# A change to a kernel

A Trainium2 kernel in raw Bass. Each change is traced through the code before it is run; then its result is given, and at the end why.

## The inputs

From the reference program:

~~~python
D_MODEL = 1024
BATCH = 1
SEQ = 1024
DEPTH = 2
GRID_W = 64
HEAD_DIM = 64
N_BRANCH = 4
BRANCH_W = 256
Q_BLOCK = 128
ROPE_THETA = 10000.0
EPS = 1e-6
NEG_INF = -1e30
MLA_HEADS = 4
MLA_Q_LORA = 256
MLA_KV_LORA = 128
MLA_NOPE = 64
MLA_ROPE = 32
MLA_V = 64
GQA_HEADS = 4
GQA_KV_HEADS = 2
DIL_PATTERNS = ((128, 1), (512, 4), (2048, 16))
DIL_GROUPS = 3
DIL_HEADS = 4
WIN_HEADS = 4
WIN_KV_HEADS = 2
WIN_HALF = 128
WIN_BLOCK = 128
T5_BUCKETS = 32
T5_MAX_DIST = 1024
T5_HEADS = DIL_GROUPS * DIL_HEADS + WIN_HEADS
IN_WIDTHS = (
    MLA_Q_LORA, MLA_KV_LORA, MLA_ROPE,
    GQA_HEADS * HEAD_DIM, GQA_KV_HEADS * HEAD_DIM, GQA_KV_HEADS * HEAD_DIM,
    DIL_GROUPS * DIL_HEADS * HEAD_DIM, DIL_GROUPS * DIL_HEADS * HEAD_DIM, DIL_GROUPS * DIL_HEADS * HEAD_DIM,
    WIN_HEADS * HEAD_DIM, WIN_KV_HEADS * HEAD_DIM, WIN_KV_HEADS * HEAD_DIM,
    N_BRANCH * BRANCH_W,
    N_BRANCH * D_MODEL,
)
IN_WIDTH = sum(IN_WIDTHS)
_drawn_inputs = setup_inputs
def setup_inputs(seed: int = 0) -> dict:
    key = jax.random.key(seed)
    ks = jax.random.split(key, 16)
    f32 = jnp.float32
    def nrm(k, shape, scale):
        return jax.random.normal(k, shape, f32) * scale
    def gain(k, shape):
        return 1.0 + 0.05 * jax.random.normal(k, shape, f32)
    return {
        "x": nrm(ks[0], (BATCH, SEQ, D_MODEL), 1.0),
        "norm_g": gain(ks[1], (DEPTH, D_MODEL)),
        "w_in": nrm(ks[2], (DEPTH, D_MODEL, IN_WIDTH), D_MODEL ** -0.5),
        "mla_q_norm_g": gain(ks[3], (DEPTH, MLA_Q_LORA)),
        "mla_kv_norm_g": gain(ks[4], (DEPTH, MLA_KV_LORA)),
        "w_mla_q_up": nrm(ks[5], (DEPTH, MLA_Q_LORA, MLA_HEADS * (MLA_NOPE + MLA_ROPE)), MLA_Q_LORA ** -0.5),
        "w_mla_kv_up": nrm(ks[6], (DEPTH, MLA_KV_LORA, MLA_HEADS * (MLA_NOPE + MLA_V)), MLA_KV_LORA ** -0.5),
        "gqa_q_norm_g": gain(ks[7], (DEPTH, HEAD_DIM)),
        "gqa_k_norm_g": gain(ks[8], (DEPTH, HEAD_DIM)),
        "win_sink": nrm(ks[9], (DEPTH, WIN_HEADS), 0.5),
        "t5_table": nrm(ks[10], (T5_BUCKETS, T5_HEADS), 0.2),
        "w_branch": nrm(ks[11], (DEPTH, N_BRANCH, BRANCH_W, D_MODEL), BRANCH_W ** -0.5),
        "w_out": nrm(ks[12], (DEPTH, D_MODEL, D_MODEL), D_MODEL ** -0.5),
        "final_norm_g": gain(ks[13], (D_MODEL,)),
    }
def setup_inputs(seed=0):
    import zlib
    import numpy as np
    out = dict(_drawn_inputs(seed))
    spreads = {}
    factors = {'norm_g': 6.371,
     'mla_q_norm_g': 8.0,
     'mla_kv_norm_g': 8.0,
     'gqa_q_norm_g': 8.0,
     'gqa_k_norm_g': 8.0,
     'win_sink': 8.0,
     't5_table': 4.069}
    for name, (base, spread) in spreads.items():
        noise = np.random.default_rng([zlib.crc32(name.encode()), seed]).standard_normal(out[name].shape)
        drawn = base * np.exp(spread * noise) if base else spread * noise
        out[name] = jnp.asarray(drawn.astype(out[name].dtype))
    for name, factor in factors.items():
        out[name] = (out[name] * factor).astype(out[name].dtype)
    return out
~~~

## The kernel

This version passes the check below. Parts that the changes do not touch are left out, as marked.

~~~python
from contextlib import ExitStack
import numpy as np
import concourse.bass as bass
from concourse import mybir
F32 = mybir.dt.float32
F32R = mybir.dt.float32r
ALU = mybir.AluOpType
ACT = mybir.ActivationFunctionType
AX = mybir.AxisListType
P = 128
S = 1024
D = 1024
DEPTH = 2
ST = S // P
KC = D // P
HALF = 512
NB = 4
BW = 256
BC = BW // P
HD = 64
HEADS = 4
# ... lines 22 to 54 left out
def shape_constants():
# ... lines 56 to 58 left out
    for kind, ((half, dilation), stride) in enumerate(zip(PATTERNS + ((WIN, 1),), STRIDES + (1,))):
        onehot[t5_bucket(off * stride), kind, np.arange(TOEP)] = 1.0
        seen = (off * stride % dilation == 0) & (np.abs(off * stride) <= half * dilation)
# ... lines 62 to 82 left out
    def inc(self, ins, sem, n=1):
        ins.then_inc(sem, n)
        self.total[sem] = self.total.get(sem, 0) + n
# ... lines 86 to 93 left out
def build(nc, x, norm_g, w_in, q_norm_g, kv_norm_g, w_q_up, w_kv_up, gqa_q_g, gqa_k_g, win_sink,
          t5_table, w_branch, w_out, final_g, c_onehot, c_mask, c_rope_a, c_rope_b, c_ident,
          out):
    with ExitStack() as ctx:
# ... lines 98 to 160 left out
        yn = rows_buf[:, 0:2 * BW].rearrange("p (b c) -> p b c", b=2)
# ... lines 162 to 211 left out
        ps = ctx.enter_context(nc.psum_tensor("ps", [P, 8, HALF], F32))
# ... lines 213 to 229 left out
        w_hi = sem("w_hi")
        w_split = sem("w_split")
# ... lines 232 to 259 left out
        stack_twice = sem("stack_twice")
        stack_rest = sem("stack_rest")
# ... lines 262 to 269 left out
        o_freed_dve = sem("o_freed_dve")
# ... lines 271 to 296 left out
        mid_sems = raw_in + x_in + [w_hi, w_split, tok_used, xh_set, xl_set]
# ... lines 298 to 305 left out
        tiles = []
# ... lines 307 to 319 left out
        units = []
        o_counts = {"dve": 0, "act": 0}
        def unit(q, k, bias, chunks, who, **more):
# ... lines 323 to 326 left out
            bank = ps[:, s % 2 * w:(s % 2 + 1) * w, :].rearrange("p b n -> p (b n)")
# ... lines 328 to 340 left out
        branches = []
        for n in range(NB):
# ... lines 343 to 358 left out
                b["passes"].append(dict(tiles=t, units=(u0, len(units))))
# ... lines 360 to 368 left out
                b["passes"].append(dict(tiles=t, units=(u0, len(units))))
            elif n == 2:
                for g, r in enumerate(STRIDES):
                    L = S // r
                    table_g = bias_mid if g == 1 else biasb
                    for hp in range(2):
# ... lines 375 to 382 left out
                        place = {w[:2]: i for i, w in enumerate(windows)}
# ... lines 384 to 403 left out
                        b["passes"].append(dict(tiles=t, units=(u0, len(units)), g=g, hp=hp, windows=windows))
# ... lines 405 to 419 left out
                b["passes"].append(dict(tiles=t, units=(u0, len(units)), windows=[(0, P * j, P) for j in range(ST)]))
# ... lines 421 to 448 left out
        def plan_units(u0, u1, y_by_tile, passes=()):
# ... lines 450 to 463 left out
        def dense_steps(b):
# ... lines 465 to 470 left out
            def tiles_of(s):
                count, more = divmod(s + 1 - u0, HEADS * at_once)
                return range((count - 1) * at_once, count * at_once) if begun(s) and more == 0 else range(0)
# ... lines 474 to 508 left out
        fill_bank, fill_freed_at = [], []
        tile_used_at = {}
        merges = toks = silus = copies = rests = 0
        fill_kind, fill_copy = [], []
        for b in branches:
# ... lines 514 to 516 left out
            for p in steps:
                tt = b["gate_tiles"] if p is b else p["tiles"]
                p["gate_fill" if p is b else "fill"] = len(fill_bank)
                for j, t in enumerate(tt):
                    for _ in range(2):
# ... lines 522 to 526 left out
                        kind = "gate" if p is b else ("kqv"[j] if n == 2 else "kqqv"[j])
# ... lines 528 to 553 left out
        def stack_at(p, kind, j, e):
            if "g" in p:
                if kind == "q":
                    return cq_stack[p["hp"]][:, e, :], cq_stack[p["hp"]][:, e, :]
                return ck_stack[p["hp"]][e][:, 0, :], ck_stack[p["hp"]][e][:, 1, :]
            if kind == "q":
                return bq_stack[:, 2 * e + j - 1, :], bq_stack[:, 2 * e + j - 1, :]
            return bk_stack[:, e, 0, :], bk_stack[:, e, 1, :]
        def fill_tokens(p, half):
            if "g" not in p:
                return lambda a: a[:, half * HALF:(half + 1) * HALF], lambda bank: bank
            r = STRIDES[p["g"]]
            w = HALF // r
            return (lambda a: a.rearrange("p (c l) -> p l c", c=r)[:, half * w:(half + 1) * w, :],
                    lambda bank: bank.rearrange("p (l c) -> p l c", c=r))
# ... lines 569 to 578 left out
        def _(sp):
# ... lines 580 to 589 left out
            with sp.Fori(0, DEPTH) as l:
# ... lines 591 to 601 left out
                def load_tile(t):
                    source, parts, branch, kk = tiles[t]
                    if t >= 2:
                        sp.wait_ge(w_split, t - 1)
# ... lines 606 to 618 left out
                for t in branches[0]["tok_tiles"][:2]:
# ... lines 620 to 630 left out
                for t in branches[0]["tok_tiles"][2:]:
# ... lines 632 to 640 left out
                for b in branches[:2]:
                    for t in b["gate_tiles"] + (branches[1]["tok_tiles"] if b["n"] == 0 else []) + b["merge_tiles"]:
                        load_tile(t)
                dilated, windowed = branches[2:]
# ... lines 645 to 650 left out
                for i, p in enumerate(dil_passes):
# ... lines 652 to 654 left out
                    for t in p["tiles"]:
                        load_tile(t)
                windowed_tiles = windowed["passes"][0]["tiles"] + windowed["gate_tiles"]
# ... lines 658 to 684 left out
        def _(pe):
            pe.wait_ge(consts_in, 16 * 3)
            pe.wait_ge(table_negated, 1)
            for kind in range(4):
                pe.matmul(ps[0:HEADS, kind, :], table[:, kind * HEADS:(kind + 1) * HEADS], onehot[:, kind, :],
                          start=True, stop=True).then_inc(toep_made, 1)
            pe.wait_ge(fold_set, 1)
            with pe.Fori(0, DEPTH) as l:
# ... lines 693 to 701 left out
                def by_channel(dst, t, half, ks=range(KC), act=None):
                    toks = slice(half * HALF, (half + 1) * HALF)
# ... lines 704 to 712 left out
                def wait_fill(f):
                    if fill_bank[f] in fill_bank[:f]:
                        before = f - 1 - fill_bank[:f][::-1].index(fill_bank[f])
                        pe.wait_ge(*fill_freed_at[before])
                def fill(f, t, half):
                    wait_fill(f)
                    inc(by_channel(ps[:, fill_bank[f], :], t, half), fill_ready)
                def one_product(dst, t, half, m, ks=range(KC), act=None):
                    i, form = divmod(m, 3)
                    k = ks[i]
                    toks = slice(half * HALF, (half + 1) * HALF)
# ... lines 724 to 727 left out
                def fills_part(f0, tt, m0, m1):
                    for m in range(m0, min(m1, 2 * len(tt) * FILL_MMS)):
                        j, i = divmod(m, FILL_MMS)
                        t, f = tt[j // 2], f0 + j
                        if i == 0:
                            pe.wait_ge(w_split, t + 1)
# ... lines 734 to 737 left out
                def value_transposes(p, v):
                    g, idx, rows = p["v_groups"][v]
                    if v == 0:
                        pe.wait_ge(*fill_freed_at[p["fill"] + (5 if "g" in p else 7)])
                    wait_tbank(pe, g)
                    for i, wi in enumerate(idx):
                        ins = pe.transpose(ps[0:rows, 4 + g % 2, i * P:(i + 1) * P],
                                           window_tokens(p["windows"][wi], STRIDES[p["g"]] if "g" in p else 1),
                                           ident[:, :])
                    inc(ins, t_ready)
                def wait_operands(p):
# ... lines 749 to 754 stand in the diff
                    mms = 3 * WSLOT
                    for m in range(m0, m1):
                        h, i = divmod(m, mms)
                        t = branches[2]["merge_tiles"][h // 2]
                        count = 4 * KC + h
                        if i == 0:
                            pe.wait_ge(w_split, t + 1)
                            if h:
                                pe.wait_ge(sig_set, count)
                        if i == FILL_MMS and h:
                            pe.wait_ge(mg_done, count)
# ... lines 766 to 771 left out
                def tok_step(t, kk, st, bank, w):
                    toks = slice(st * P, (st + 1) * P)
                    dst = ps[:, bank, 0:w]
# ... lines 775 to 782 left out
                def tok_product(tt, w, enter, ready, banks=range(ST), ahead=0, kks_ahead=2):
                    for kk, t in enumerate(tt):
                        pe.wait_ge(w_split, t + 1)
# ... lines 786 to 792 left out
                tok_a = branches[0]["tok_tiles"]
                for st in range(ST):
                    if st >= ST - AHEAD:
                        ahead = st - (ST - AHEAD)
                        pe.wait_ge(xl_set, ahead + 1)
                        for kk in range(2):
                            pe.wait_ge(w_split, tok_a[kk] + 1)
# ... lines 800 to 808 left out
                def logits(s):
                    u = units[s]
                    for c in range(0, u["k"].shape[1], HALF):
                        w = min(HALF, u["k"].shape[1] - c)
                        rest = u.get("k_rest")
                        dst = u["product_at"][:, c:c + w]
                        ins = pe.matmul(dst, u["q"], u["k"][:, c:c + w], start=True, stop=rest is None)
                        if rest is not None:
                            ins = pe.matmul(dst, u["q"], rest[:, c:c + w], start=False, stop=True)
                    inc(ins, lg_ready)
                def transposes(s):
                    pe.wait_ge(exp_done, s + 1)
                    for g, chunks in units[s]["groups"]:
                        wait_tbank(pe, g)
                        for i, (m, c0, _) in enumerate(chunks):
# ... lines 824 to 826 left out
                def values(s, u0):
                    nonlocal pg
                    u = units[s]
                    if s - 2 >= u0:
                        v = units[s - 2]
                        pe.wait_ge(o_freed_dve if v["who"] == "dve" else o_freed_act, v["o_count"])
                    n, total = 0, len(u["chunks"])
                    for g, chunks in u["groups"]:
                        who, count = tgroups[g]
                        pe.wait_ge(t_freed_dve if who == "dve" else t_freed_act, count)
                        for i, (m, _, v) in enumerate(chunks):
# ... lines 838 to 842 left out
                def merge_gate_ahead(b, i):
                    t = b["merge_tiles"][i // 2]
                    pe.wait_ge(w_split, t + 1)
                    inc(by_channel(ps[:, i, :], t, i % 2), gates_ahead)
                def transposes_part(s, part):
                    pe.wait_ge(exp_done, s + 1)
                    g, chunks = units[s]["groups"][part]
                    wait_tbank(pe, g)
                    for i, (m, c0, _) in enumerate(chunks):
                        ins = pe.transpose(ps[0:m, 4 + g % 2, i * P:(i + 1) * P],
                                           units[s]["prob"][:, c0:c0 + m], ident[:, :])
                    inc(ins, t_ready)
                def dense_attention(b):
# ... lines 856 to 861 stand in the diff
                            logits(s)
                        if paired(s - 4):
                            pair = (s - 4) // 2
                            pe.wait_ge(pair_emptied, pair + 1)
# ... lines 866 to 874 stand in the diff
                            u = units[s - 3]
                            if begun(s - 7):
                                pe.wait_ge(o_freed_dve, units[s - 7]["o_count"])
                            pe.wait_ge(t_freed_dve, tgroups[u["groups"][-1][0]][1])
                            for j, (_, _, v) in enumerate(u["chunks"]):
                                for rest in range(2):
                                    ins = pe.matmul(u["product"], v, pair_probs((s - 3) // 2, rest, j),
                                                    start=j == 0 and rest == 0, stop=j == ST - 1 and rest == 1)
                            inc(ins, pair_ready)
                        if begun(s - 1):
                            transposes_part(s - 1, 0)
                        if 0 <= s - u1 < 4:
                            i = s - u1
                            pe.wait_ge(exp_done, u1)
                            if b["n"] == 0:
                                pe.wait_ge(w_split, branches[1]["tok_tiles"][0] + 1)
                                tok_step(branches[1]["tok_tiles"][0], 0, i, i, HALF)
                            else:
                                merge_gate_ahead(b, i)
                    for v in units[u1 - 2:u1]:
                        pe.wait_ge(o_freed_dve, v["o_count"])
                def y_transposes(g, y):
                    wait_tbank(pe, g)
                    for c in range(BC):
                        ins = pe.transpose(ps[:, 4 + g % 2, c * P:(c + 1) * P], y[:, c * P:(c + 1) * P], ident[:, :])
                    inc(ins, t_ready)
# ... lines 901 to 906 left out
                for b in branches:
# ... lines 908 to 913 left out
                    for i, t in enumerate(b["gate_tiles"] if n == 1 else []):
                        pe.wait_ge(w_split, t + 1)
                        for half in range(2):
                            pe.wait_ge(mg_done, merged - 3 + 2 * i + half)
                            fill(f + 2 * i + half, t, half)
                    if n == 3:
                        for j, t in enumerate(p["tiles"][:3]):
                            pe.wait_ge(w_split, t + 1)
                            for half in range(2):
                                fill(p["fill"] + 2 * j + half, t, half)
                        for st in range(ST):
                            pe.wait_ge(yn_set, st // 4 + 1)
                            y_transposes(branches[2]["y"][st], yc[:, st // 4, st % 4, :])
                    f = p["fill"]
                    for j, t in enumerate(p["tiles"]):
                        if n == 3 and j < 3:
                            continue
                        pe.wait_ge(w_split, t + 1)
                        for half in range(2):
                            if n == 2 and j < 2:
                                pe.wait_ge(mg_done, merged - 3 + 2 * j + half)
                            fill(f + 2 * j + half, t, half)
                    if n == 3:
                        for i, t in enumerate(b["gate_tiles"]):
                            pe.wait_ge(w_split, t + 1)
                            for half in range(2):
                                fill(b["gate_fill"] + 2 * i + half, t, half)
# ... lines 941 to 979 left out
                    if n < 2:
# ... lines 981 to 984 left out
                        pe.wait_ge(*fill_freed_at[p["fill_end"] - 1])
# ... lines 986 to 994 left out
                    if n >= 2:
                        for s in range(u0, u1 + ly):
# ... lines 997 to 1009 left out
                            if n == 2 and s < u1:
                                if i < len(b["passes"][k]["v_groups"]):
                                    value_transposes(b["passes"][k], i)
                                if k + 1 < len(b["passes"]):
                                    after = b["passes"][k + 1]
                                    fills_part(after["fill"], after["tiles"], PART * i, PART * (i + 1))
# ... lines 1016 to 1022 left out
                            if n != 2 and u0 <= s - ly < u1 and units[s - ly]["head"] == HEADS - 1:
                                v = units[s - ly]
                                pe.wait_ge(o_freed_dve, v["o_count"])
                                y_transposes(next(y), yn[:, v["st"] % 2, :])
                        for v in units[u1 - 2:u1]:
                            pe.wait_ge(o_freed_dve if v["who"] == "dve" else o_freed_act, v["o_count"])
# ... lines 1029 to 1038 left out
                    if n == 0:
                        tok_product(branches[1]["tok_tiles"], 512, lambda kk, st: None, tok_ready, ahead=4, kks_ahead=1)
                        pe.wait_ge(tok_freed, 2 * ST)
                        pe.wait_ge(v_rest, 2 * ST)
                    for i, t in enumerate(b["merge_tiles"]):
                        pe.wait_ge(w_split, t + 1)
                        for half in range(2):
# ... lines 1046 to 1057 left out
                            if n == 0 and i >= 4:
                                st = 2 * (i - 4) + half
                                pe.wait_ge(rope_set, ST + st + 1)
                                for g, heads in zip(branches[1]["prep"][st], (range(4), range(4, 6))):
                                    wait_tbank(pe, g)
                                    for j, h in enumerate(heads):
                                        twice = b_out[:, h, :, :].rearrange("p x c -> p (x c)")
                                        ins = pe.transpose(ps[:, 4 + g % 2, j * P:(j + 1) * P], twice, ident[:, :])
# ... lines 1066 to 1081 left out
        def _(act):
# ... lines 1083 to 1089 left out
            with act.Fori(0, DEPTH) as l:
                inc = counts.inc
                chain = Chain(act, act_chain, counts)
                def empty_group(g, dst, src, scale=1.0):
                    act.wait_ge(t_ready, g + 1)
                    inc(act.activation(dst, src, ACT.Copy, scale=scale), t_freed_act)
                for s in range(ST + 2):
                    if s < ST:
                        if s >= 2:
                            act.wait_ge(xt_ready, s - 1)
                        inc(act.activation(prob[:, s % 2, :], acc_x[:, s, :], ACT.Copy, scale=rstd[:, s:s + 1]), xn_set)
                    if 0 <= s - 2:
                        st = s - 2
                        act.wait_ge(xg_set, st + 1)
                        inc(act.activation(xh[:, :, st * P:(st + 1) * P], xg[:, st % 2, :, :], ACT.Copy), xh_set)
                pg = 0
                def exps(s, u0):
# ... lines 1107 to 1120 left out
                    if u.get("sink"):
                        i = s - branches[3]["passes"][0]["units"][0]
# ... lines 1123 to 1125 left out
                def dilated_out(s):
# ... lines 1127 to 1129 left out
                    inc(act.activation(cst[:, i, u["e"], 0:HD], u["o"], ACT.Copy), o_freed_act)
                    if u["e"] == 0:
                        return
                    act.wait_ge(o_freed_act, u["o_count"])
# ... lines 1134 to 1140 left out
                for st in range(ST):
                    act.wait_ge(tok_ready, st + 1)
                    inc(act.activation(araw[:, st, :], ps[:, A_BANKS[st], 0:A_W], ACT.Copy), tok_freed)
                def empty_fill(p, j, n):
                    f = p["fill"] + j
                    j, half = divmod(j, 2)
                    kind = fill_kind[f]
                    act.wait_ge(fill_ready, f + 1)
                    bank = ps[:, fill_bank[f], :]
                    if kind == "v":
                        inc(act.activation(vT[:, half * HALF:(half + 1) * HALF], bank, ACT.Copy), fill_freed)
                        return
                    place, seen = fill_tokens(p, half)
                    for e in range(2):
                        own = slice(e * HD, (e + 1) * HD)
# ... lines 1156 to 1167 stand in the diff
                    empty_group(g, dst[0:rows, idx[0]:idx[0] + len(idx), :],
                                ps[0:rows, 4 + g % 2, 0:len(idx) * P].rearrange("p (t c) -> p t c", c=P))
                def merge_gate(count, bank, dst, ring):
                    act.wait_ge(mg_ready, count + 1)
                    if count % 16 >= ring:
                        act.wait_ge(mg_done, count + 1 - ring)
                    inc(act.activation(dst, ps[:, bank, :], ACT.Sigmoid), sig_set)
                def silu_sigmoid(b, j):
                    f = b["gate_fill"] + j
# ... lines 1177 to 1182 left out
                def merged_high(k):
                    act.wait_ge(mg_done, 6 * KC + 2 * k + 2)
                    inc(act.activation(xh[:, k, :], acc_m[:, k, :], ACT.Copy), xh_set)
                def split_high(n):
                    act.wait_ge(t_freed_dve, tgroups[branches[n]["y"][-1]][1])
                    for half in range(2):
                        toks = slice(half * HALF, (half + 1) * HALF)
                        inc(act.activation(yh[:, :, toks], gs[:, :, toks], ACT.Copy), yh_set)
                merged = 0
                for b in branches:
# ... lines 1193 to 1199 left out
                    if n == 2:
                        for j in range(2 * len(p["tiles"])):
# ... lines 1202 to 1215 left out
                    if n == 0:
                        for s in range(1, ST + 4):
# ... lines 1218 to 1220 left out
                            if s - 1 < ST:
# ... lines 1222 to 1226 left out
                                act.activation(a_qn[:, i % 2, 0:HEADS, :],
                                               ps[:, 6, 0:HEADS * QA].rearrange("p (h c) -> p h c", h=HEADS),
                                               ACT.Copy)
                                act.activation(a_qn[:, i % 2, HEADS, NOPE:QA], araw[:, i, 3 * P:3 * P + ROPE],
                                               ACT.Copy)
                                act.activation(a_kn[:, i % 2, :, 0:NOPE], heads[:, :, 0:NOPE], ACT.Copy)
                                inc(act.activation(va[:, i, :, 0:HD], heads[:, :, NOPE:], ACT.Copy), up_freed)
# ... lines 1234 to 1244 left out
                    if n < 2:
                        def high_part(x, part):
                            g = units[x]["groups"][part][0]
                            act.wait_ge(t_ready, g + 1)
                            inc(act.activation(pt_slots[:, x % SLOTS, 0, 4 * part:4 * part + 4, :],
                                               ps[:, 4 + g % 2, :].rearrange("p (j t) -> p j t", t=P), ACT.Copy), pt_high)
                        for s, begun, paired, _ in dense_steps(b):
# ... lines 1252 to 1255 left out
                            if paired(s - 3):
# ... lines 1257 to 1260 left out
                                inc(act.activation(pair_out[:, pair % 2, :], units[s - 3]["product"], ACT.Copy),
# ... lines 1262 to 1264 left out
                    if n >= 2:
                        for s in range(u0, u1 + lv):
# ... lines 1267 to 1288 left out
                            if after:
                                for j in range(2 * len(after["tiles"])):
                                    if i == emptied_in(j):
                                        empty_fill(after, j, n)
                    if n == 2:
                        for half in range(2):
                            act.wait_ge(dil_diff, half + 1)
                            inc(act.activation(d_exp, d_arg, ACT.Exp), dil_exp)
                            if half == 0:
                                for j in range(2):
                                    empty_fill(branches[3]["passes"][0], j, 3)
# ... lines 1300 to 1303 left out
                    if n == 0:
                        for st in range(ST):
                            act.wait_ge(tok_ready, ST + st + 1)
                            act.activation(b_rows[st], ps[:, st, 0:BW + P], ACT.Copy)
                            inc(act.activation(vb[st][:, :, 0:HD], ps[:, st, BW + P:].rearrange("p (h c) -> p h c", h=2),
                                               ACT.Copy), tok_freed)
                    act.wait_ge(yl_set, 2 * (n + 1))
                    for i in range(2 * KC):
# ... lines 1312 to 1316 left out
                        if n == 0 and i >= KC:
                            st = i - KC
                            for g, high in zip(branches[1]["prep"][st], (bq_stack, bk_stack[:, :, 0, :])):
                                act.wait_ge(t_ready, g + 1)
                                c = high.shape[1]
                                inc(act.activation(high[:, :, st * P:(st + 1) * P],
                                                   ps[:, 4 + g % 2, 0:c * P].rearrange("p (c t) -> p c t", c=c),
                                                   ACT.Copy), stack_high)
# ... lines 1325 to 1337 left out
            for st in range(ST):
                if st >= 2:
                    act.wait_ge(fin_done, st - 1)
                act.activation(fin_x[:, st % 2, :], acc_x[:, st, :], ACT.Copy, scale=rstd[:, st:st + 1]).then_inc(fin_scaled, 1)
        @block.vector
        def _(dve):
# ... lines 1344 to 1352 left out
            with dve.Fori(0, DEPTH) as l:
# ... lines 1354 to 1361 left out
                for s in range(ST + 1):
# ... lines 1363 to 1372 left out
                    if 0 <= s - 1:
                        st = s - 1
                        toks = slice(st * P, (st + 1) * P)
                        dve.wait_ge(xh_set, st + 1)
                        dve.wait_ge(xg_set, st + 1)
                        inc(dve.tensor_tensor(xl[:, :, toks], xg[:, st % 2, :, :], xh[:, :, toks].bitcast(F32),
                                              ALU.subtract), xl_set)
                pg = 0
                powers = 0
                def rsqrt_mean(n):
                    nonlocal powers
# ... lines 1384 to 1409 left out
                def outputs(s):
                    u = units[s]
                    dve.wait_ge(exp_done, s + 1)
                    if u.get("sink"):
                        i = s - branches[3]["passes"][0]["units"][0]
# ... lines 1415 to 1418 left out
                    inc(dve.tensor_scalar(yn[:, u["st"] % 2, h * HD:(h + 1) * HD], u["o"],
                                          rs[:, s % U_MAX:s % U_MAX + 1], None, ALU.mult), o_freed_dve)
                def gated(g, st):
                    toks = slice(st * P, (st + 1) * P)
                    dve.wait_ge(t_ready, g + 1)
                    inc(dve.tensor_tensor(gs[:, :, toks],
                                          ps[:, 4 + g % 2, 0:BC * P].rearrange("p (c t) -> p c t", c=BC),
                                          gs[:, :, toks], ALU.mult), t_freed_dve)
# ... lines 1427 to 1437 left out
                rsqrt_mean(2 * ST)
                def silu(b, j):
                    c, half = divmod(j, 2)
                    toks = slice(half * HALF, (half + 1) * HALF)
                    dve.wait_ge(silu_set, b["n"] * 2 * BC + j + 1)
                    inc(dve.tensor_tensor(gs[:, c, toks], ps[:, fill_bank[b["gate_fill"] + j], :], gs[:, c, toks],
                                          ALU.mult), silu_done)
                def stack_rests(p, f):
                    j, half = divmod(f - p["fill"], 2)
# ... lines 1447 to 1458 stand in the diff
                        dve.wait_ge(stack_high, base + e + 1)
                        if kind == "q":
# ... lines 1461 to 1469 stand in the diff
                    inc(dve.tensor_tensor(xl[:, k, :], acc_m[:, k, :], xh[:, k, :].bitcast(F32), ALU.subtract), xl_set)
                def merge_product(count, i, bank, sg):
                    c, half = divmod(i, 2)
                    dst = acc_m[:, c, half * HALF:(half + 1) * HALF]
                    dve.wait_ge(sig_set, count + 1)
                    if count < 2 * KC:
                        inc(dve.tensor_tensor(dst, ps[:, bank, :], sg, ALU.mult), mg_done)
                    else:
                        step(dve.tensor_tensor(sg, ps[:, bank, :], sg, ALU.mult))
                        inc(dve.tensor_tensor(dst, dst, sg, ALU.add), mg_done)
                merged = 0
                for b in branches:
# ... lines 1482 to 1485 left out
                    if n == 0:
# ... lines 1487 to 1492 left out
                        for s in range(ST + 4):
# ... lines 1494 to 1529 left out
                            if 0 <= s - 1 < ST:
# ... lines 1531 to 1533 left out
                                inc(dve.tensor_tensor(va[:, i, :, HD:], values, va[:, i, :, 0:HD].bitcast(F32),
                                                      ALU.subtract), v_rest)
                    u0, u1 = b["span"]
                    if n == 3:
                        dve.wait_ge(bias_in[3], 16 * HEADS)
                    y = iter(b["y"])
                    lt, lv, ly = lags(u0)
                    def rest_part(x, part):
                        g = units[x]["groups"][part][0]
                        dve.wait_ge(pt_high, 2 * x + part + 1)
                        slot, some = x % SLOTS, slice(4 * part, 4 * part + 4)
                        inc(dve.tensor_tensor(pt_slots[:, slot, 1, some, :],
# ... lines 1546 to 1558 stand in the diff
                            rest_part(s - 1, 0)
                    if n == 2:
                        for f in range(b["passes"][0]["fill"], b["passes"][0]["fill_end"]):
                            stack_rests(b["passes"][0], f)
                    if n >= 2:
                        for s in range(u0, u1 + ly):
                            if n == 2 and s < u1 and (s - u0) % 32 == 0:
                                dve.wait_ge(bias_in[(s - u0) // 32], 16 * HEADS)
                            if s < u1:
# ... lines 1568 to 1586 left out
                            if n != 2 and u0 <= s - ly < u1 and units[s - ly]["head"] == HEADS - 1:
                                gated(next(y), units[s - ly]["st"])
# ... lines 1589 to 1592 left out
                            if n == 2 and k + 1 < len(b["passes"]):
                                after = b["passes"][k + 1]
                                for j in range(2 * len(after["tiles"])):
                                    if i == emptied_in(j):
                                        stack_rests(after, after["fill"] + j)
# ... lines 1598 to 1601 left out
                    if n == 2:
                        windowed = branches[3]["passes"][0]
                        for half in range(2):
# ... lines 1605 to 1611 left out
                            for g in range(GROUPS):
                                ins = dve.tensor_tensor(d_arg4[:, g], d_min, field(g, HD), ALU.subtract)
# ... lines 1614 to 1632 left out
                            if half == 0:
                                for f in range(windowed["fill"], windowed["fill"] + 2):
                                    stack_rests(windowed, f)
                        for st in range(ST):
                            gated(b["y"][st], st)
                        for f in range(windowed["fill"] + 2, windowed["fill"] + 6):
                            stack_rests(windowed, f)
                    for half in range(2):
                        toks = slice(half * HALF, (half + 1) * HALF)
                        dve.wait_ge(yh_set, 2 * n + half + 1)
                        inc(dve.tensor_tensor(yl[:, :, toks], gs[:, :, toks], yh[:, :, toks].bitcast(F32),
                                              ALU.subtract), yl_set)
# ... lines 1645 to 1647 left out
                    if n == 0:
                        for st in range(ST):
                            dve.wait_ge(tok_freed, ST + st + 1)
                            inc(dve.tensor_tensor(vb[st][:, :, HD:], ps[:, st, BW + P:].rearrange("p (h c) -> p h c", h=2),
                                                  vb[st][:, :, 0:HD].bitcast(F32), ALU.subtract), v_rest)
                    for i in range(2 * KC):
# ... lines 1654 to 1664 left out
                        if n == 0 and c >= 4:
                            for st in (2 * (c - 4) + half,):
# ... lines 1667 to 1670 left out
                                rows = heads(b_rows[st])
                                step(dve.tensor_tensor(
                                    rows, rows, rstd[:, 6 * st:6 * st + 6].unsqueeze(2).to_broadcast([P, 6, HD]), ALU.mult))
                                for a, lo, hi in ((0, 0, 4), (1, 4, 6)):
                                    chain.add(dve.tensor_tensor(
                                        rows[:, lo:hi, :], rows[:, lo:hi, :],
                                        gqg[:, a, :].unsqueeze(1).to_broadcast([P, hi - lo, HD]), ALU.mult))
                                chain.settle()
                                chain.add(dve.tensor_tensor(
                                    heads(b_cos), rows, rope_b[:, st, 0, :].unsqueeze(1).to_broadcast([P, 6, HD]), ALU.mult))
                                for x1 in range(2):
                                    for a in range(2):
                                        at = a * 32 + x1 * 16
                                        of = a * 32 + (1 - x1) * 16
                                        chain.add(dve.tensor_tensor(
                                            heads(b_sin)[:, :, at:at + 16], rows[:, :, of:of + 16],
                                            rope_b[:, st, 1, at:at + 16].unsqueeze(1).to_broadcast([P, 6, 16]), ALU.mult))
                                chain.settle()
                                if st >= 1:
                                    dve.wait_ge(t_ready, branches[1]["prep"][st - 1][1] + 1)
# ... lines 1691 to 1698 left out
                        if n == 0 and c >= 4:
                            st = i - KC
                            gq, gk = branches[1]["prep"][st]
                            toks = slice(st * P, (st + 1) * P)
                            dve.wait_ge(stack_high, 2 * st + 1)
                            rest = bq_stack[HD:, :, toks]
                            inc(dve.tensor_tensor(rest, ps[HD:, 4 + gq % 2, :].rearrange("p (c t) -> p c t", c=HEADS),
                                                  rest.bitcast(F32), ALU.subtract), t_freed_dve)
                            dve.wait_ge(stack_high, 2 * st + 2)
                            inc(dve.tensor_tensor(bk_stack[:, :, 1, toks],
                                                  ps[:, 4 + gk % 2, 0:2 * P].rearrange("p (c t) -> p c t", c=2),
                                                  bk_stack[:, :, 0, toks].bitcast(F32), ALU.subtract), t_freed_dve)
# ... lines 1711 to 1731 left out
        def _(pool):
# ... lines 1733 to 1735 left out
            with pool.Fori(0, DEPTH) as l:
                inc = counts.inc
                highs = 0
                ahead_tiles = branches[1]["merge_tiles"][:2] + branches[3]["merge_tiles"][:1]
                def split(t):
                    nonlocal highs
                    source, parts, branch, kk = tiles[t]
# ... lines 1743 to 1746 left out
                    elif t - 2 in ahead_tiles:
                        pool.wait_ge(gates_ahead, 2 * ahead_tiles.index(t - 2) + 2)
                        parts = [tuple(a[:, t % 2, k, 0:w] for a in (wraw, wh, wl))
                                 for k in (slice(0, KC), slice(KC, WSLOT))]
                    else:
                        parts = [tuple(a[:, t % 2, 0:WSLOT if branch is not None else KC, 0:w] for a in (wraw, wh, wl))]
                    for i, (raw, high, rest) in enumerate(parts):
                        if t == out_tiles[1]:
                            pool.wait_ge(gates_done, 1)
                        elif t >= 2 and i == len(parts) - 1:
                            pool.wait_ge(*tile_used_at[t - 2])
                        highs += 1
                        inc(pool.tensor_copy(high, raw), w_hi)
                        pool.wait_ge(w_hi, highs)
                        ins = pool.tensor_tensor(rest, raw, high.bitcast(F32), ALU.subtract)
                    inc(ins, w_split)
# ... lines 1763 to 1770 stand in the diff
                        power(1, 0, 6 * ST)
                def clear(sems):
                    for s in sems:
                        if s in counts.total:
                            pool.wait_ge(s, counts.total[s])
                    for s in sems:
                        pool.sem_clear(s)
                pool.wait_ge(xh_set, ST + KC)
# ... lines 1779 to 1793 left out
def kernel(**inputs):
# ... lines 1795 to 1799 left out
    for name, a in given + list(shape_constants().items()):
        arrays[f"in_{name}_dram"] = a
        args.append(nc.dram_tensor(f"in_{name}_dram", a.shape, mybir.dt.from_np(a.dtype), kind="ExternalInput").ap())
    args.append(nc.dram_tensor("out_0_dram", (1, S, D), F32, kind="ExternalOutput").ap())
# ... lines 1804 to 1806 left out
~~~

## The check

Each version is built for the chip and then run in the instruction-level simulator with its race detector on. The run must end, and the outputs must be finite and agree with the reference within bounds. A version can fail by a data race, a semaphore race, a deadlock, NaN or inf, wrong values, a read of memory that it has not written, or a refusal by the build. The simulator fills memory that was never written with NaN and refuses most reads of bytes that still belong to an earlier tile. The race detector takes semaphore waits and drains, with what follows from them, as order. Queue order serves between TensorE's matmuls and transposes, except in the row-tile case below; on another engine it does not order a compute instruction's write after an earlier compute instruction's read, whatever the distance. It also counts as data races, when nothing orders them, two engines on one PSUM bank and 32-partition quadrant, reads included; two matmuls from different row tiles of one tiling mode into one bank and quadrant; and two Pool instructions in which different Q7 cores both read or both write the same 16 partitions, the cores being counted from each operand's start partition. A wait on an engine's compute instruction covers its earlier compute instructions. Most reads of SBUF or PSUM bytes last written under another tensor's name are refused, padding included.

## Change 1, to the kernel above

~~~diff
--- before.py
+++ after.py
@@ -749,6 +749,7 @@
                     if "g" not in p:
                         pe.wait_ge(t_freed_act, tgroups[p["v_groups"][-1][0]][1])
                     pe.wait_ge(*fill_freed_at[p["fill"] + (3 if "g" in p else 5)])
+                    pe.wait_ge(stack_twice, fill_copy[p["fill"] + 1][2])
                     if p is branches[2]["passes"][0]:
                         pe.wait_ge(*fill_freed_at[p["fill"] + 5])
                 def merge_part(m0, m1):
@@ -856,6 +857,9 @@
                     u0, u1 = b["span"]
                     y = iter(b["y"])
                     for s, begun, paired, tiles_of in dense_steps(b):
+                        for st in tiles_of(s - 6):
+                            pe.wait_ge(o_freed_dve, units[s - 6]["o_count"])
+                            y_transposes(next(y), yn[:, st % 2, :])
                         if begun(s):
                             if s - 2 >= u0:
                                 pe.wait_ge(exp_done, s - 1)
@@ -866,9 +870,6 @@
                             for e, v in enumerate(pair_units(pair)):
                                 inc(pe.matmul(units[v]["o"], pair_out[:, pair % 2, e * P:(e + 1) * P],
                                               fold[:, :], start=True, stop=True), pv_done)
-                        for st in tiles_of(s - 6):
-                            pe.wait_ge(o_freed_dve, units[s - 6]["o_count"])
-                            y_transposes(next(y), yn[:, st % 2, :])
                         if begun(s - 2):
                             transposes_part(s - 2, 1)
                         if paired(s - 3):
@@ -1156,12 +1157,6 @@
                         high = stack_at(p, kind, j, e)[0]
                         inc(act.activation(place(high[own, :]), seen(bank[own, :]), ACT.Copy,
                                            scale=-SCALE if kind == "q" else 1.0), stack_high)
-                    if kind == "k":
-                        for e in range(2):
-                            own, other = slice(e * HD, (e + 1) * HD), slice((1 - e) * HD, (2 - e) * HD)
-                            high = stack_at(p, kind, j, e)[0]
-                            ins = act.activation(place(high[other, :]), seen(bank[own, :]), ACT.Copy)
-                        inc(ins, stack_twice)
                 def empty_values(p, v, n):
                     g, idx, rows = p["v_groups"][v]
                     dst = cv[p["hp"]] if n == 2 else bv
@@ -1447,12 +1442,10 @@
                     kind = fill_kind[f]
                     if kind == "v":
                         return
-                    _, count, twice = fill_copy[f]
+                    _, count, _ = fill_copy[f]
                     place, seen = fill_tokens(p, half)
                     bank = ps[:, fill_bank[f], :]
                     base = STACKS_B + 2 * (count - 1)
-                    if kind == "k":
-                        dve.wait_ge(stack_twice, twice)
                     for e in range(2):
                         own, other = slice(e * HD, (e + 1) * HD), slice((1 - e) * HD, (2 - e) * HD)
                         high, rest = stack_at(p, kind, j, e)
@@ -1461,9 +1454,8 @@
                             ins = dve.scalar_tensor_tensor(place(rest[other, :]), seen(bank[own, :]), -SCALE,
                                                            place(high[own, :].bitcast(F32)), ALU.mult, ALU.subtract)
                             continue
-                        for rows in (own, other):
-                            ins = dve.tensor_tensor(place(rest[rows, :]), seen(bank[own, :]),
-                                                    place(high[own, :].bitcast(F32)), ALU.subtract)
+                        ins = dve.tensor_tensor(place(rest[own, :]), seen(bank[own, :]),
+                                                place(high[own, :].bitcast(F32)), ALU.subtract)
                     inc(ins, stack_rest)
                 def merged_rest(k):
                     dve.wait_ge(xh_set, ST + k + 1)
@@ -1546,13 +1538,13 @@
                                               ps[:, 4 + g % 2, :].rearrange("p (j t) -> p j t", t=P),
                                               pt_slots[:, slot, 0, some, :].bitcast(F32), ALU.subtract), t_freed_dve)
                     for s, begun, paired, tiles_of in dense_steps(b) if n < 2 else []:
+                        for st in tiles_of(s - 6):
+                            gated(next(y), st)
                         if begun(s):
                             maxima(s, u0)
                         if paired(s - 5):
                             outputs(s - 6)
                             outputs(s - 5)
-                        for st in tiles_of(s - 6):
-                            gated(next(y), st)
                         if begun(s - 2):
                             rest_part(s - 2, 1)
                         if begun(s - 1):
@@ -1763,8 +1755,20 @@
                 def power(i, lo, hi):
                     pool.wait_ge(var_set, i + 1)
                     inc(pool.tensor_tensor(rstd[:, lo:hi], var[:, lo:hi], halfpow[:, lo:hi], ALU.pow), rstd_set)
+                def keys_twice(p):
+                    for f in range(p["fill"], p["fill"] + 2):
+                        pool.wait_ge(*fill_freed_at[f])
+                        place, _ = fill_tokens(p, f - p["fill"])
+                        for e in range(2):
+                            own, other = slice(e * HD, (e + 1) * HD), slice((1 - e) * HD, (2 - e) * HD)
+                            for a in stack_at(p, "k", 0, e):
+                                ins = pool.tensor_copy(place(a[other, :]), place(a[own, :]))
+                        inc(ins, stack_twice)
+                twice_after = {p["tiles"][0] + (2 if "g" in p else 3): p for b in branches[2:] for p in b["passes"]}
                 for t in range(len(tiles)):
                     split(t)
+                    if t in twice_after:
+                        keys_twice(twice_after[t])
                     if t == branches[0]["gate_tiles"][0]:
                         power(0, 0, 2 * ST)
                     if t == branches[0]["merge_tiles"][4]:
~~~

### Trace

1. The hunks, in order.
- H1: `wait_operands` on TensorE gains `pe.wait_ge(stack_twice, fill_copy[p["fill"] + 1][2])`.
- H2, H3: in `dense_attention` the `tiles_of(s - 6)` block (`o_freed_dve` wait, `y_transposes` of `yn` into banks 4/5, `t_ready`) moves to the head of the step.
- H4: ScalarE no longer copies a key fill into `high[other, :]`; its `stack_twice` increment goes.
- H5, H6: VectorE drops the `stack_twice` wait and writes only `rest[own, :]`.
- H7: `gated` (`t_ready`, `gs`, `t_freed_dve`) moves to the head of the VectorE step.
- H8: Pool gains `keys_twice`: waits on `fill_freed_at[f]`, copies 64 partitions `own` to `other` in `ck_stack`/`bk_stack`, increments `stack_twice`; issued after `split(tiles[0] + 2)` or `+ 3`.

2. H2/H3 against H7: can the moved block wait for something later in its own step? Relative to u0, `outputs(s - 6)` and `outputs(s - 5)` run where `paired(s - 5)`. TensorE waits for `units[s - 6]["o_count"]`, and `tiles_of(x)` is non-empty when x + 1 - u0 is a multiple of `HEADS * at_once`, so x - u0 is odd: for at_once = 2, x = 7, 15, and so on. With pairs (0,1), (2,3), ..., `pair = (s - 4) // 2` and `outputs(s - 6), outputs(s - 5)` make `paired` true on the odd unit. Unit 7 is therefore output at s = 12, and its transposes are issued at s = 13. `outputs(7)` belongs to the step before, on VectorE, and needs the fold matmuls of pair 3, which TensorE issues at s = 11. No cycle arises from this wait. `paired` itself is in the left-out lines 465 to 470.

3. The transpose group numbering. `inc(ins, t_ready)` counts in TensorE program order, and consumers wait `t_ready >= g + 1`. In a step, the increments of `t_ready` come from `y_transposes`, `transposes_part(s - 2, 1)`, `transposes_part(s - 1, 0)`. Before the move the order was y, part 1, part 0; afterwards it is the same, since the block passes only `logits(s)` and the fold matmuls, which increment `lg_ready` and `pv_done`. On VectorE, `gated` passes only `maxima` and `outputs`; `t_freed_dve` keeps the order gated, `rest_part(s - 2, 1)`, `rest_part(s - 1, 0)`. The counts hold.

4. The `yn` slots. `gated(g, st)` waits `t_ready >= g + 1`, so the transposes have finished reading `yn[:, st % 2, :]`. The next `outputs` that writes `yn[:, u["st"] % 2, ...]` runs in a later step, before and after the move; the write follows the wait, the same order as before. At s = 13, `gated` waits on TensorE step 13, whose head needs `o_freed_dve` from step 12 and `wait_tbank` on a group two earlier, freed by `rest_part` in step 12. `maxima(13)` is delayed, and nothing at the head of TensorE's step depends on it.

5. H4 to H6: the waits that go. VectorE's `stack_twice` wait kept it off `bank` while ScalarE made the extra reads. Remaining: `dve.wait_ge(stack_high, base + e + 1)`. For e = 0, VectorE reads `bank[0:64]` while ScalarE may read `bank[64:128]`: quadrants 0-1 against 2-3, no shared quadrant. For e = 1 the wait covers both ScalarE reads. The query kind already has this shape, and the partition ranges themselves close the question.

6. H1's count. `fill_copy[f]` is `(_, count, twice)`; `twice` was the running number of key fills. Key fills are j = 0, halves 0 and 1, for `"kqv"` and `"kqqv"`, that is `p["fill"]` and `p["fill"] + 1`. Pool increments once per such fill: pass 1 gives 1, 2; the six dilated passes reach 12; the windowed pass 13, 14. The wait for fill + 1 asks 2, 4, ..., 14, matching. The entry is built in left-out lines 528 to 553.

7. Pool's wait `fill_freed_at[f]`. TensorE uses the same entry before refilling the bank, so for a key fill it must cover VectorE's `stack_rest` increment, the last reader; that follows `stack_high`. So `high[own]` and `rest[own]` for that half are written before Pool reads them, under the same tensor name. The write to `other` after the previous pass's logits on that `hp` stack is ordered through ScalarE's write of `own`, provided the left-out lines order that one.

8. Deadlock through Pool's queue? Dilated pass: tiles k, q, v are t0, t0+1, t0+2; `keys_twice` follows `split(t0 + 2)`, which waits for tile t0 to be used. The key fills need only `w_split >= t0 + 1`. ScalarE empties them at `emptied_in(j)` during the previous pass, which needs no later split. Windowed pass: `keys_twice` follows `split(t0 + 3)`; TensorE fills `p["tiles"][:3]` first, VectorE runs `stack_rests` for fill, fill + 1 at `half == 0`. The gate tiles split afterwards are awaited later. The printed lines show no cycle.

9. Legality of the Pool copies. Both operands are SBUF, 64 partitions, starting at 0 and 64, same dtype; no PSUM operand. The printed lines show no refusal ground.

10. Neighbours on Pool. One fill issues four `tensor_copy` with no wait between them: `high[e=0]` reads 0-63, writes 64-127; `rest[e=0]` the same; `high[e=1]` reads 64-127, writes 0-63; `rest[e=1]` the same. The check counts cores from each operand's start partition. Copy 2 reads partitions 0-63 with cores 0-3 and writes 64-127 with cores 0-3. Copy 3 reads 64-127 with cores 0-3 and writes 0-63 with cores 0-3. Among the copies, partitions 0-15 are read by core 0 in copies 1-2 only and written in 3-4 only, so the both-read or both-write condition is not met inside this group.

11. Against `split`. Its instructions cover 128 partitions from 0: partitions 64-79 are read and written by core 4. Copy 1 writes 64-79 with core 0; copy 3 reads 64-79 with core 0. Different cores both write, and both read, the same 16 partitions. Are they ordered? The Trainium skill, GPSIMD Engine Reference, states that consecutive Pool instructions are no barrier between cores. Before: `split(t0 + 2)` ends with `tensor_tensor(rest, ...)`, `inc(ins, w_split)`; Pool does not wait on `w_split`, and `fill_freed_at[fill]` follows only `w_split >= t0 + 1`, not t0 + 3. So that subtract, where core 4 writes 64-79, is unordered with copy 1, where core 0 writes 64-79. After: the next `split` opens with `pool.tensor_copy(high, raw)` behind `tile_used_at[t - 2]`, the use of the query tile, which does not follow `stack_twice`. Pool never waits on `stack_twice` before `clear`.

12. Weighing. The reorder, the counts and the queue cycles close. The remaining fault is step 11: no printed wait joins the 128-partition split with the offset-64 copies, on any schedule, and it is met at the first `keys_twice`, in the first dilated pass. The rule as stated names partitions, not bytes; were it limited to shared bytes, the version would pass. The forecast is a data race on Pool.

Verdict before the run: it fails with a data race (chance of passing: 30 in 100).

### Result

The version failed with a data race.

~~~text
RaceCondition: Serialization hazard (Pool instruction with Q7 core 4 writing SBUF partitions 64-79 then Pool instruction with Q7 core 0 writing SBUF partitions 64-79): the earlier instruction is Pool instruction #74 and engine Pool is only synchronized with Pool instructions through #73 when the current instruction issues; two Q7 cores both reading, or both writing, the same 16 SBUF partitions at the same time can corrupt data and hang the Pool engine (seen on trn2 hardware). Make the Pool engine wait for the earlier instruction's completion before it issues the current one.
Earlier instruction:
I-13884 :  PL TensorTensor wait:S[w_hi]>=33 out=[dt.float32r@wl_set:[[2560, 128], [1, 1024]]] in=[dt.float32@wraw_set:[[2560, 128], [1, 1024]], dt.float32@wh_set:[[2560, 128], [1, 1024]]] op=AluOpType.subtract  update:S[w_split]++1
Current instruction:
I-13886 :  PL TensorCopy wait:S[stack_rest]>=1 out=[dt.float32r@gs_split_set+131072:[[2048, 64], [1, 512]]] in=[dt.float32r@gs_split_set:[[2048, 64], [1, 512]]] 
~~~

## Trying a fix

Step 11 found this: Pool #74 is the `w_split` subtract, with core 4 on partitions 64-79, and the copy waiting `stack_rest` >= 1 puts core 0 there. Pool must wait for `w_split` before `keys_twice`, and for `stack_twice` after it, since the next `split` repeats the hazard.

~~~diff
--- before.py
+++ after.py
@@ -1765,8 +1765,10 @@
                                 ins = pool.tensor_copy(place(a[other, :]), place(a[own, :]))
                         inc(ins, stack_twice)
+                        pool.wait_ge(stack_twice, fill_copy[f][2])
                 twice_after = {p["tiles"][0] + (2 if "g" in p else 3): p for b in branches[2:] for p in b["passes"]}
                 for t in range(len(tiles)):
                     split(t)
                     if t in twice_after:
+                        pool.wait_ge(w_split, t + 1)
                         keys_twice(twice_after[t])
                     if t == branches[0]["gate_tiles"][0]:
~~~

Each `split` increments `w_split` once, so t + 1 covers the subtract and all earlier Pool work; `fill_copy[f][2]` is the count VectorE formerly awaited for that fill. Both waits name increments already issued by Pool, so they add no cycle. Copies reuse the same cores among themselves. The copy waited for `stack_rest`, which likely follows the dense branches, so their reordering has probably run. The left-out stack reuse and tile order remain the risk. Chance of passing: 82 in 100.

The patched version passed the check.

With the two waits the reported race is gone; the `w_split` wait is the one that orders the reported pair. The patched version was not run on a chip. The patch cures the fault and keeps every hunk of the change. The wait after a pass's first key fill is more order than the core rule needs, since the second fill uses the same cores. Pool gives up the overlap of `split` with the copies. The `stack_twice` wait was not tested alone.

## Why change 1 failed

The rule comes from the check: Q7 cores are counted from each operand's start partition, and two unordered cores may not both read or both write the same 16 partitions, even in different tensors. In the kernel before the change the printed Pool instructions all start at partition 0, so each partition group kept one core.

The message reports corruption and hangs on trn2. The Trainium skill, GPSIMD Engine Reference, agrees that consecutive Pool instructions are no barrier between cores.

The trace in hindsight. The forecast of a data race was right, and step 11 decided it.

The message settles step 12's doubt: the rule goes by partitions, since the two outputs are different tensors; "the version would pass" under a byte rule was not run. The copy's wait on `stack_rest` bears out step 7's inference about `fill_freed_at` for the first key fill. The patched version, which keeps the reorder, supports steps 2 to 4 in the simulator. Step 2 assumed `paired` and "at_once = 2"; steps 4, 6, 7 and 8 rested in part on left-out lines. Step 8's "during the previous pass" does not fit the first dilated pass, which no dilated pass precedes: VectorE runs its `stack_rests` before the units of that branch.

Step 10's finding is borne out by the patched version, in which the four copies of one fill still run with no wait between them. Step 11's second pair, the copies against the next `split`, was not run separately, as the patch waits on both sides.

To carry over. When a change adds a Pool compute instruction, moves its operands to another start partition or takes away a wait between two of them, count the Q7 cores from each operand's start partition and compare with the Pool instructions before and after it. Where different cores both read, or both write, the same 16 partitions, in any tensor, look for a wait of Pool that follows the earlier instruction's completion, or an explicit drain of Pool between the two; a wait on a later Pool compute instruction covers it too.
